# A change to a kernel

A Trainium2 kernel in raw Bass. Each change is traced through the code before it is run; then its result is given, and at the end why.

## The inputs

From the reference program:

~~~python
D_MODEL = 1024
BATCH = 1
SEQ = 1024
DEPTH = 1
D_MIX = D_MODEL
HEAD_DIM = 64
N_Q_HEADS = 8
N_KV_HEADS = 2
Q_PER_KV = N_Q_HEADS // N_KV_HEADS
D_ATTN = N_Q_HEADS * HEAD_DIM
D_CONV = D_MIX - D_ATTN
CONV_WIDTH = 31
WINDOW = 128
BLOCK = 128
N_BUCKETS = 32
MAX_EXACT = N_BUCKETS // 2
MAX_DISTANCE = 128
D_FF = int(math.ceil(8 * D_MODEL / 3 / 256) * 256)
EPS = 1e-6
D_Q = N_Q_HEADS * HEAD_DIM
D_KV = N_KV_HEADS * HEAD_DIM
D_IN = D_Q + 2 * D_KV + 2 * D_CONV
CHUNK = 64
Q_BLOCK = 128
MEM_LEN = 256
MLA_HEADS = 4
MLA_Q_RANK = 256
MLA_KV_RANK = 128
MLA_NOPE = 64
MLA_ROPE = 32
MLA_V = 128
ROPE_THETA = 10000.0
FOX_HEADS = 4
FOX_DIM = 64
CHK_HEADS = 4
CHK_DIM = 64
CHK_LEFT = 8
BAND = (CHK_LEFT + 1) * CHUNK
REL_MAX = 128
REL_SIZE = (CHUNK - 1) + REL_MAX + 1
A_WIDTH = MLA_HEADS * MLA_V
B_WIDTH = FOX_HEADS * FOX_DIM
C_WIDTH = CHK_HEADS * CHK_DIM
MIX_WIDTH = A_WIDTH + B_WIDTH + C_WIDTH
IN_WIDTH = sum(IN_SIZES)
CROSS_HEADS = 4
CROSS_DIM = 128
def setup_inputs(seed=0):
    out = dict(first_inputs(seed))
    for name, value in second_inputs(seed + 1).items():
        if name != "x":
            out[name + "_2"] = value
    return out
def setup_inputs(seed=0):
    import zlib
    import numpy as np
    out = dict(_drawn_inputs(seed))
    spreads = {}
    factors = {'attn_sinks': 8.0,
     'q_norm_2': 6.653,
     'norm_cross_2': 8.0,
     'norm_mem_2': 8.0,
     'norm_ffn_2': 2.757}
    for name, (base, spread) in spreads.items():
        noise = np.random.default_rng([zlib.crc32(name.encode()), seed]).standard_normal(out[name].shape)
        drawn = base * np.exp(spread * noise) if base else spread * noise
        out[name] = jnp.asarray(drawn.astype(out[name].dtype))
    for name, factor in factors.items():
        out[name] = (out[name] * factor).astype(out[name].dtype)
    return out
~~~

## The kernel

This version passes the check below. Parts that the changes do not touch are left out, as marked.

~~~python
import math
from contextlib import ExitStack
import numpy as np
import concourse.bass as bass
from concourse import mybir
F32 = mybir.dt.float32
F32R = mybir.dt.float32r
ACT = mybir.ActivationFunctionType
ALU = mybir.AluOpType
AX = mybir.AxisListType
S = 1024
D = 1024
NT = 8
# ... lines 14 to 19 left out
KB = 1024
RT = D ** -0.5
RING = 5
# ... lines 23 to 80 left out
def weight_chunks(I, t2):
    plan, first = [], {}
# ... lines 83 to 113 left out
        first[name] = len(plan)
# ... lines 115 to 140 left out
    first["chunk"] = len(plan)
# ... lines 142 to 155 left out
    first["uq"] = len(plan)
    uq = []
    for k in range(2):
        src = I["w_uq_2"][0][k * 128:(k + 1) * 128, :].rearrange("p (h c) -> p h c", h=4)
        for a, b, at in ((0, 96, 0), (80, 96, 96), (64, 80, 112)):
            uq.append((lambda s, k=k, at=at, n=b - a: s[:, 512 * k:512 * k + 512].rearrange(
                "p (h c) -> p h c", h=4)[:, :, at:at + n], src[:, :, a:b]))
    plan.append((1024, uq))
    plan.append((768, [(lambda s: s[:, 0:768], I["w_ukv_2"][0])]))
    first["wo"] = len(plan)
# ... lines 166 to 188 left out
def build(nc, ctx, I, out_dram):
    BASE = 16512
    off = {"stage": BASE, "wh": BASE + 8 * KB, "wl": BASE + (8 + 4 * RING) * KB}
    off["ah"] = off["wl"] + 4 * RING * KB
    off["al"] = off["ah"] + 32 * KB
    off["extra"] = SCRATCH + 128
    off["sg"] = off["al"] + 32 * KB
    off["big"] = off["sg"] + 4 * KB
    off["small"] = off["big"] + 88 * KB
    def sb(name, shape, at, dt=F32):
        return nc.alloc_sbuf_tensor_at(name, shape, dt, offset=at)
    def big(name, shape, kb, dt=F32):
        return sb(name, shape, off["big"] + int(kb * KB), dt)
    P = ctx.enter_context(nc.psum_tensor("P", [128, 8, 512], F32))
    PF = P[:, :, :].rearrange("p b n -> p (b n)")
    stage = [sb(f"stage{i}", [128, 1024], off["stage"] + 4 * KB * i) for i in range(2)]
    WH = [sb(f"wh{i}", [128, 1024], off["wh"] + 4 * KB * i, F32R) for i in range(RING)]
    WL = [sb(f"wl{i}", [128, 1024], off["wl"] + 4 * KB * i, F32R) for i in range(RING)]
    WS = [sb(f"ws{i}", [128, 1024], off["wl"] + 4 * KB * i) for i in range(RING)]
    stage += [sb("stage2", [128, 1024], off["sg"]), big("stage3", [128, 1024], 72)]
    AH = sb("ah", [128, 8, 1024], off["ah"], F32R)
    AL = sb("al", [128, 8, 1024], off["al"], F32R)
    SG = [sb(f"sg{i}", [128, 512], off["sg"] + 2 * KB * i) for i in range(2)]
    at = off["small"]
    smalls = {}
    for name, n in (("ident", 128), ("nhalf", 8), ("epsc", 8), ("sinks", 8), ("nsink", 8), ("warm", 8), ("stats", 480),
                    ("ra", 64), ("causal", 128), ("fbias", 1)):
        smalls[name] = sb(name, [128, n], at)
# ... lines 217 to 227 left out
    mm, tp, sc, pv = (signal(PE, "pe_" + n) for n in ("products", "transposes", "scores", "values"))
    wh, ah, cp, ex, sq, gl = (signal(AC, "act_" + n) for n in (
# ... lines 230 to 247 left out
    signals = [mm, tp, sc, pv, wh, ah, cp, ex, sq, gl, al, ev, xn, res, mx, sm, tap, zf, wd, wl, rs, ro, pz, ws, l_const,
# ... lines 249 to 265 left out
    plan, first = weight_chunks(I, t2_dram)
    lows_by_dve = {*range(1, 22), *range(first["chunk"], first["chunk"] + 4)}
# ... lines 268 to 311 left out
        for before in ring_before[user]:
# ... lines 313 to 335 left out
        before = slot_before[n]
# ... lines 337 to 344 left out
    def load_to(c):
        e = SP.e
        while loaded[0] < min(c + 1, len(plan)):
            n = loaded[0]
            if plan[n][1]:
                slot_free(SP, n)
            down_name, i = in_downs(n)
            if down_name and 28 <= i < 39:
                SP.wait_ge(l_t2[(i - 28) % 2], (down_name, i - 28))
            for dst, src in plan[n][1]:
                e.dma_start(dst(stage[place(n)]), src).then_inc(*l_stage[place(n)].up(n))
            loaded[0] += 1
    def send_to(c):
        e = AC.e
        while sent[0] < min(c + 1, len(plan)):
            n = sent[0]
            if in_sevens(n)[0] is None and in_downs(n)[0] is None:
                AC.wait_ge(l_stage[place(n)], n)
                ring_free(AC, (None, n))
                e.activation(WH[n % RING][:, 0:plan[n][0]], stage[place(n)][:, 0:plan[n][0]], ACT.Copy).then_inc(*wh.up(n))
            sent[0] += 1
    def low_half(port, n, sig):
        w = plan[n][0]
        port.wait_ge(wh, n)
        port.e.tensor_tensor(WL[n % RING][:, 0:w], stage[place(n)][:, 0:w], WH[n % RING][:, 0:w].bitcast(F32),
                             ALU.subtract).then_inc(*sig.up(n))
    def low_to(c):
        while lowered[0] < min(c + 1, len(plan)):
            n = lowered[0]
            if n not in lows_by_dve and in_sevens(n)[0] is None and in_downs(n)[0] is None:
                low_half(PL, n, wl)
            lowered[0] += 1
# ... lines 377 to 404 left out
    def transposed_hi(n, key, banks, t, k0, free=()):
        e = AC.e
        for g in range(0, n, 4):
# ... lines 408 to 411 left out
            e.activation(AH[:, k0 + g:k0 + g + w, 128 * t:128 * t + 128],
                         P[:, b, 0:128 * w].rearrange("p (k c) -> p k c", k=w), ACT.Copy).then_inc(*ah.up((key, g)))
    def transposed_lo(n, key, banks, t, k0):
        e = DV.e
        for g in range(0, n, 4):
            b, w = banks[g // 4], min(4, n - g)
            DV.wait_ge(ah, (key, g))
# ... lines 419 to 587 left out
    ALS = sb("als", [128, 8, 1024], off["al"])
# ... lines 589 to 600 left out
    class PairedPass(Pass):
# ... lines 602 to 638 left out
        def turn_act(self, u, banks):
# ... lines 640 to 643 left out
            for i, op in enumerate(("B11", "B21")):
                AC.wait_ge(cp, (self.name, op, u))
                AC.e.activation(self.part(op, u)[0], self.whole(op, u), ACT.Copy).then_inc(
                    *ah.up(((self.name, u), 4 * i)))
        def turn_dve(self, u, banks):
            for i, op in enumerate(("B11", "B21")):
                hi, lo = self.part(op, u)
                DV.wait_ge(ah, ((self.name, u), 4 * i))
                DV.e.tensor_tensor(lo, self.whole(op, u), hi.bitcast(F32), ALU.subtract).then_inc(
                    *al.up(((self.name, u), 4 * i)))
        def late_act(self, u):
            AC.wait_ge(tp, ((self.name, u + 4), 4))
            AC.wait_ge(mm, (self.name, 1, u + 4))
            AC.e.activation(self.part("B22", u)[0], self.bank(self.late_banks(u)[1]), ACT.Copy).then_inc(
                *ah.up((self.name, "B22", u)))
        def late_dve(self, u):
# ... lines 660 to 665 left out
            DV.wait_ge(ah, (self.name, "B22", u))
# ... lines 667 to 678 left out
        def upper_act(self, op, u):
# ... lines 680 to 684 left out
            AC.e.activation(self.part(op, u)[0], self.whole(op, u), ACT.Copy).then_inc(*ah.up((self.name, op, u)))
        def lower_dve(self, op, u):
            hi, lo = self.part(op, u)
            DV.wait_ge(ah, (self.name, op, u))
# ... lines 689 to 786 left out
    def input_loads():
# ... lines 788 to 796 left out
        load_to(0)
        row(2)
        load_to(1)
        for t in range(3, 8):
            row(t)
        load_to(2)
# ... lines 803 to 805 left out
        load_to(3)
# ... lines 807 to 830 left out
    def mixer1_loads():
        e = SP.e
        input_loads()
        load_to(first["kvq"] + 4)
# ... lines 835 to 838 left out
        load_to(first["mem_k"] + 2)
# ... lines 840 to 1112 left out
    def mixer1_pool():
        x_root(0)
        x_root(1)
        low_to(0)
        for t in range(2, 8):
            x_root(t)
        low_to(4)
# ... lines 1120 to 1127 left out
    MH = sb("mh", [128, 8, 256], off["ah"] + 16 * KB, F32R)
    ML = sb("ml", [128, 8, 256], off["al"] + 16 * KB, F32R)
    mem_sq = sb("mem_sq", [128, 1024], off["ah"] + 16 * KB)
    memx = [sb(f"memx{i}", [128, 1024], off["ah"] + (24 + 4 * i) * KB) for i in range(2)]
    gmem = sb("gmem", [128, 1024], off["al"] + 24 * KB)
    xk_out = sb("xk_out", [128, 4, 256], off["al"] + 28 * KB)
    xv_out = sb("xv_out", [128, 2, 512], off["ah"] + 24 * KB)
# ... lines 1135 to 1169 left out
    def mem_loads():
# ... lines 1171 to 1175 left out
        load_to(first["out"] + 1)
# ... lines 1177 to 1180 left out
    def swa_pe():
# ... lines 1182 to 1204 left out
        def values(i):
            n, g = swa[i]
            nb, b = swa_width(i) // 128, 5 + n % 2
            if g == 0:
                claim(b, ev, ("swa_o", n))
            PE.wait_ge(*((ev if swa_on_dve(i) else cp), ("swa_pt", i)))
            for gg in range(2):
                PE.wait_ge(cp, ("v1", gg))
            for j in range(2):
                h = 2 * g + j
                for kb in range(nb):
                    ins = e.matmul(P[:, b, 64 * h:64 * h + 64], pt1[i % 2][:, nb * j + kb, :],
                                   v1[:, n + 1 - nb + kb, 64 * (g // 2):64 * (g // 2) + 64], start=kb == 0,
                                   stop=kb == nb - 1)
            ins.then_inc(*pv.up(("swa", i)))
# ... lines 1220 to 1257 left out
        for i in range(N1 + 3):
# ... lines 1259 to 1262 left out
            if i >= 3:
                values(i - 3)
# ... lines 1265 to 1283 left out
    def swa_act():
        e = AC.e
        def turned(i):
# ... lines 1287 to 1304 left out
        for i in range(N1 + 3):
            if 2 <= i <= N1 + 1:
                turned(i - 2)
# ... lines 1308 to 1323 left out
            if 8 <= i <= 11:
# ... lines 1325 to 1327 left out
                e.activation(MH[:, 4 * g:4 * g + 4, 128 * k:128 * k + 128],
                             P[:, SWA_BANK["mem", k, g], :].rearrange("p (k c) -> p k c", k=4), ACT.Copy).then_inc(*ah.up(("mem", k, g)))
# ... lines 1330 to 1341 left out
    def swa_dve():
        e = DV.e
        def turned(i):
# ... lines 1345 to 1398 left out
        for i in range(N1 + 3):
# ... lines 1400 to 1403 left out
            if 9 <= i <= 12:
                k, g = (i - 9) // 2, (i - 9) % 2
                DV.wait_ge(ah, ("mem", k, g))
# ... lines 1407 to 1412 left out
            if 2 <= i <= N1 + 1:
                turned(i - 2)
# ... lines 1415 to 1432 left out
    def swa_pool():
        for i in range(N1 + 3):
# ... lines 1435 to 1437 left out
            if i in SEND_AT and i >= 20:
                low_to(SEND_AT[i])
# ... lines 1440 to 1457 left out
    def z_act(th, c):
# ... lines 1459 to 1467 left out
        AC.e.activation(ZH[:, c, cs], ZS[c][:, :], ACT.Copy).then_inc(*ah.up(("z", th, c)))
    def z_dve(th, c):
        cs = slice(512 * th, 512 * th + 512)
        DV.wait_ge(ah, ("z", th, c))
# ... lines 1472 to 1500 left out
    def pw_act():
        e = AC.e
        for th in range(2):
            for m in range(4):
                AC.wait_ge(mm, ("pw", th, m))
                AC.wait_ge(l_kv, "all")
                e.activation(AH[:, 4 + m, 512 * th:512 * th + 512], P[:, PW_BANKS[th][m], :], ACT.Copy).then_inc(
                    *ah.up(("pw", th, m)))
# ... lines 1509 to 1515 left out
    def pw_dve():
        e = DV.e
        for th in range(2):
            for m in range(4):
                cs = slice(512 * th, 512 * th + 512)
                DV.wait_ge(ah, ("pw", th, m))
# ... lines 1522 to 1528 left out
    def pw_pool():
        low_to(first["out"])
        PL.ends("mixer1")
        low_to(first["out"] + 1)
# ... lines 1533 to 1537 left out
    def wo_began(port):
        after(port, "mla")
        stored(port, "ffn1")
    def co_began(port):
        after(port, "cross")
        stored(port, "wo")
# ... lines 1544 to 1666 left out
    class LoadedPass(PairedPass):
        def early_loads(self):
            e = SP.e
            after(SP, "xq")
            stored(SP, "wo")
# ... lines 1672 to 1735 left out
    wo_pass = Pass("wo", 0, h2, None, I["norm_cross_2"][0], h3, wo_began)
    co_pass = LoadedPass("co", 1, h3, None, I["norm_ffn_2"][0], h4, co_began)
    final_pass = DownPass("final", 0, h4, None, I["final_norm_2"], None, down_began("final"))
    def rows_loads(ps, ahead):
        ps.start_loads()
        load_to(ahead)
# ... lines 1742 to 1763 left out
    def rows_pool(ps, base, n, following):
        low_to(base + n - 1)
# ... lines 1766 to 1794 left out
    def wo_ready(j, p, t):
        k = WO_ORDERS[j][p]
        return [(al, (("mla" if k < 4 else "fox" if k < 6 else "chunk", t), 0))]
    def wo_order(j, p):
        return WO_ORDERS[j][p]
    def co_ready(j, p, t):
        return [(al, (("cross", t), 0))]
# ... lines 1802 to 1807 left out
    SB = big("sb", [128, 4, 512], 76)
# ... lines 1809 to 1814 left out
    ES = {u: sb(f"es{i}", [128, 512], off["extra"] + 2 * KB * i) for i, u in enumerate(EARLY_SUMS)}
    ES[2, "S2"] = ES[0, "S2"]
    class Ffn:
        last = NF - 1
        third_lows = ((2, "S2"), (2, "S3"), (2, "S1"))
        def __init__(self, weights, turned, ps):
            self.name, self.turned, self.ps = ps.name, turned, ps
# ... lines 1822 to 1838 left out
        def sp(self):
            name, D = self.name, self.down
            SP.wait_ge(res, (self.turned.name, NT - 1))
            load_to(self.up + 39)
            SP.wait_ge(tp, ((self.turned.name, NT - 1), 4))
            for u in range(4):
                self.load_row(u)
            for u in range(len(DOWN)):
                load_to(D + self.piece_of(u))
# ... lines 1848 to 1858 left out
            else:
                for i, t in enumerate(ORDER[4:]):
                    self.ps.load(t)
                    if i < 2:
                        load_to(D + DOWN_PIECES + i)
                load_to(D + DOWN_PIECES + 3)
# ... lines 1865 to 1890 left out
        def product(self, m, op):
# ... lines 1892 to 1901 left out
            if m < 2:
                for r in self.turned.operand(MOVING[op]):
# ... lines 1904 to 1910 left out
        def pe(self):
            T = self.turned
# ... lines 1913 to 1962 left out
        def upper(self, u):
# ... lines 1964 to 1972 left out
            AC.e.activation(hi, src, ACT.Copy).then_inc(*wh.up((self.name, (m, op))))
# ... lines 1974 to 2005 left out
        def act(self):
            T = self.turned
# ... lines 2008 to 2103 left out
        def down_upper(self, u):
# ... lines 2105 to 2112 left out
            AC.e.activation(self.rows_place(u)[0], RF[b][:, :], ACT.Copy).then_inc(*ah.up((self.name, "split", u)))
# ... lines 2114 to 2121 left out
            AC.e.activation(self.weight_place(u)[0], self.weight_whole(u), ACT.Copy).then_inc(
                *wh.up((self.name, "d", u)))
# ... lines 2124 to 2136 left out
        def lower_dve(self, m, op):
# ... lines 2138 to 2140 left out
            DV.wait_ge(wh, (self.name, (m, op)))
# ... lines 2142 to 2195 left out
        def dve(self):
            T = self.turned
# ... lines 2198 to 2292 left out
        def down_lower(self, u):
            self.weight_sum(u + 1)
            hi, lo = self.rows_place(u)
            DV.wait_ge(ah, (self.name, "split", u))
# ... lines 2297 to 2299 left out
            DV.wait_ge(wh, (self.name, "d", u))
# ... lines 2301 to 2387 left out
        def lower(self, m, op):
# ... lines 2389 to 2391 left out
            PL.wait_ge(wh, (self.name, (m, op)))
            PL.e.tensor_tensor(lo, src, hi.bitcast(F32), ALU.subtract).then_inc(*wl.up((self.name, (m, op))))
        def first_units_pool(self):
            self.turned.began(PL)
# ... lines 2396 to 2424 left out
        def pool(self):
            T = self.turned
# ... lines 2427 to 2476 left out
    class Heads:
# ... lines 2478 to 2480 left out
        biased, paired = False, False
        def pt(self, x, g, w):
            return self.turned[x % 2][:, g:g + w, :]
        def at(self, x):
            return x // 4, x % 4
        def view(self, x):
            a, b = self.width(x // 4)
            W, p = b - a, self.pairs[x % len(self.pairs)][0]
            if self.kind == "chunk" and W > 512:
# ... lines 2490 to 2495 left out
        def steps(self):
            return self.n + (4 if self.paired else 3)
        def ended(self, it):
            x = it - (4 if self.paired else 3)
            return x // 4 if x >= 0 and x % 4 == 3 else None
        def pair_values_pe(self, x):
            (i, h), nb, k0 = self.at(x), self.view(x)[0] // 128, self.width(x // 4)[0] // 128
            claim(6, cp, (self.kind, "pair", x))
            for y in (x - 1, x):
                for g in range(0, nb, 4):
                    PE.wait_ge(ev if self.turns_by_dve(y, g) else cp, (self.kind, "pt", y, g))
            for kb in range(nb):
                for y in range(2):
                    ins = PE.e.matmul(P[64 * y:64 * y + 64, 6, 0:128], self.v(h - 1 + y, k0 + kb),
                                      self.pt(x - 1 + y, kb, 1)[:, 0, :], start=kb == 0, stop=kb == nb - 1)
            ins.then_inc(*pv.up((self.kind, x)))
        def pair_copy_act(self, x):
# ... lines 2513 to 2515 left out
            AC.e.activation(self.pairs_out[x // 2 % 2][:, :], P[:, 6, 0:128], ACT.Copy).then_inc(
                *cp.up((self.kind, "pair", x)))
        def pair_turn_pe(self, x):
# ... lines 2519 to 2522 left out
            PE.e.transpose(P[:, 7, 64 * h - 64:64 * h + 64], self.pairs_out[x // 2 % 2][:, :], ident[:, :]).then_inc(
                *tp.up((self.kind, "pair", x)))
        def pe(self):
            e = PE.e
            freed = mx if self.biased else ex
            for it in range(self.steps()):
# ... lines 2529 to 2545 left out
                if 2 <= it <= self.n + 1:
                    x = it - 2
                    nb = self.view(x)[0] // 128
                    for g in range(0, nb, 4):
                        b, w = turn_bank((self.kind, x, g)), min(4, nb - g)
                        claim(b, ev if self.turns_by_dve(x, g) else cp, (self.kind, "pt", x, g))
# ... lines 2552 to 2556 left out
                if self.paired and it >= 5 and it % 2:
                    self.pair_turn_pe(it - 4)
                if self.paired and it >= 4 and it % 2 == 0 and it - 3 < self.n:
                    self.pair_values_pe(it - 3)
                if it >= 3 and not self.paired:
# ... lines 2562 to 2566 left out
                    for g in range(0, nb, 4):
                        PE.wait_ge(ev if self.turns_by_dve(x, g) else cp, (self.kind, "pt", x, g))
                    for kb in range(nb):
                        ins = e.matmul(P[:, b, self.dv * h:self.dv * h + self.dv], self.pt(x, kb, 1)[:, 0, :],
# ... lines 2571 to 2576 left out
            if self.kind != "mla":
# ... lines 2578 to 2585 left out
        def copy_turned(self, port, x):
            nb = self.view(x)[0] // 128
            for g in range(0, nb, 4):
# ... lines 2589 to 2592 left out
                if self.paired and x >= 3:
                    port.wait_ge(pv, (self.kind, (x - 3) | 1))
                elif x >= 2 and not self.paired:
                    port.wait_ge(pv, (self.kind, x - 2))
                dst = self.pt(x, g, w)
                src = P[:, turn_at[(self.kind, x, g)], 0:128 * w].rearrange("p (k c) -> p k c", c=128)
                if port is DV:
                    port.e.tensor_copy(dst, src).then_inc(*ev.up((self.kind, "pt", x, g)))
                else:
                    port.e.activation(dst, src, ACT.Copy).then_inc(*cp.up((self.kind, "pt", x, g)))
        def last_turn(self, x):
            return tp, (self.kind, x, 4 * ((self.view(x)[0] // 128 - 1) // 4))
        def act(self):
            e = AC.e
            self.began(AC)
            for it in range(self.steps()):
                self.filling_act(it)
                if self.paired and it >= 5 and it % 2:
# ... lines 2611 to 2613 left out
                if it < self.n:
# ... lines 2615 to 2617 left out
                    if self.biased:
# ... lines 2619 to 2623 left out
                    e.activation(dst, dst if self.biased else src, ACT.Exp, bias=head_cols(it)[0],
                                 scale=-1.0 if self.biased else 1.0, accum_out=head_rows(i)[0][:, h:h + 1]).then_inc(*ex.up((self.kind, it)))
                if self.ended(it) is not None:
                    self.square(self.ended(it))
                if it in self.sends:
                    send_to(self.sends[it])
# ... lines 2630 to 2633 left out
        def square(self, i):
            s, n = group_cols(i)[0], self.nh * self.dv
# ... lines 2636 to 2640 left out
        def dve(self):
            e = DV.e
            self.began(DV)
            for it in range(self.steps()):
# ... lines 2645 to 2649 left out
                if self.ended(it) is not None:
                    i = self.ended(it)
                    b = 7 if self.paired else 6 + i % 2
# ... lines 2653 to 2656 left out
                    DV.wait_ge(*((tp, (self.kind, "pair", 4 * i + 3)) if self.paired else (pv, (self.kind, 4 * i + 3))))
                    self.out_free(i)
                    e.tensor_tensor(self.outs[i % len(self.outs)][:, :].rearrange("p (h d) -> p h d", h=self.nh),
                                    P[:, b, 0:self.nh * self.dv].rearrange("p (h d) -> p h d", h=self.nh),
                                    rden.unsqueeze(2).to_broadcast([128, self.nh, self.dv]),
# ... lines 2662 to 2683 left out
        def pool(self):
            for i in range(NT):
                self.roots(i)
            PL.ends(self.kind)
        def roots(self, i):
            s, v, r = group_cols(i)
            inverse_rms(s, epsc[:, 0:1], v, r, (self.kind, i), (sq, (self.kind, i)))
# ... lines 2691 to 2702 left out
    gout = sb("gout", [128, 1024], off["sg"])
    fqs = big("fqs", [128, 4, 1024], 70.5, F32R)
    fk1 = big("fk1", [128, 4, 1024], 16, F32R)
    fk2 = [sb(f"fk2_{i}", [128, 1024], off["extra"] + 4 * KB * i, F32R) for i in range(3)] + [big("fk2_3", [128, 1024], 4, F32R)]
    fb = sb("fb", [128, 4, 1024], off["al"])
# ... lines 2708 to 2735 left out
    def chunk_sp():
        e = SP.e
        load_to(first["cv"] + 1)
# ... lines 2739 to 2744 left out
        load_to(first["fv"] + 2)
    def chunk_in_pe():
        for th in (1, 0):
            for i, (key, m) in enumerate(CHUNK_BANKS):
                columns_group(key, m, th, first["chunk"] + i, chunk_bank(key, m, th), (al, (key, m, th)),
# ... lines 2750 to 2757 left out
    def chunk_in_act():
        e = AC.e
        c = first["chunk"]
        def queries(m, th):
# ... lines 2762 to 2766 left out
            ins.then_inc(*ah.up(("cq", m, th)))
        def keys(m, th):
# ... lines 2769 to 2775 left out
            ins.then_inc(*ah.up(("ck", m, th)))
# ... lines 2777 to 2797 left out
    def chunk_in_dve():
        e = DV.e
        def queries(m, th):
            DV.wait_ge(ah, ("cq", m, th))
# ... lines 2802 to 2808 left out
        def keys(m, th):
            DV.wait_ge(ah, ("ck", m, th))
# ... lines 2811 to 2813 left out
                    cs = slice(512 * th, 512 * th + 512)
                    ins = e.tensor_tensor(ck2[64 * o_:64 * o_ + 64, 2 * m + s_, cs], P[64 * s_:64 * s_ + 64, chunk_bank("ck", m, th), :],
                                          ck1[64 * s_:64 * s_ + 64, 2 * m + s_, cs].bitcast(F32), ALU.subtract)
            ins.then_inc(*al.up(("ck", m, th)))
        low_by_dve_to(first["chunk"] + 3)
        for turn in ffn1_pass.last_turns:
            ffn1_pass.turn_dve(*turn)
        DV.ends("cq")
        for th in (1, 0):
            for m in range(2):
                queries(m, th)
            for m in range(2):
                keys(m, th)
        DV.wait_ge(l_b2, "all")
        e.memset(b2[0:64, :, 576:640], -NEG)
        e.memset(b2[64:128, :, 0:64], -NEG).then_inc(*zf.up("b2"))
        DV.ends("chunk_in")
    def chunk_in_pool():
        low_to(first["chunk"] + 3)
        PL.ends("cq")
        low_to(first["chunk"] + 8)
        PL.ends("chunk_in")
# ... lines 2836 to 2847 stand in the diff
            return max(0, 128 * i - 512), 128 * i + 128
        def q(self, h, i):
            return cqs[:, h, 128 * i:128 * i + 128]
        def k(self, h, a, b):
            return [ck1[:, h, a:b], ck2[:, h, a:b]]
        def v(self, h, kb):
            return cv[:, kb, 64 * h:64 * h + 64]
        def inputs_ready(self, port, it):
            if it in (3, 7):
                port.wait_ge(cp, ("cv", CV_EARLY - 1 if it == 3 else NT - 1))
            if it:
                return
            for m in range(2):
                for th in range(2):
                    port.wait_ge(al, ("cq", m, th))
                    port.wait_ge(al, ("ck", m, th))
        def began(self, port):
            after(port, "chunk_in")
        def maximum(self, x):
            W, _, src = self.view(x)
            dst, bias = self.probs[x % 3][:, 0:W], b2[:, x % 4, 640 - W:640]
            if W > 512:
                dst, bias = (v_.rearrange("p (a n) -> p a n", a=2) for v_ in (dst, bias))
            DV.wait_ge(sc, (self.kind, x))
            DV.wait_ge(zf, "b2")
            self.negated_maximum(x, src, dst, bias)
        def junk(self, i):
            return yc[:, i, :]
        def out_free(self, i):
            if i >= 1:
                DV.wait_ge(xn, ("chunk", i - 1))
        def later_pe(self, it):
            if CV_EARLY + it < NT:
                token_group("cv", first["cv"], 4, 256, cv_bank, cp, "ffn1", tiles=(CV_EARLY + it,))
        def filling_act(self, it):
            if CV_EARLY <= CV_EARLY + it - 1 < NT:
                cv_copy_act(CV_EARLY + it - 1)
# ... lines 2885 to 2892 stand in the diff
                if i < 2:
                    low_to(self.sends[3 + 3 * i])
                self.roots(i)
            PL.ends(self.kind)
    chunked = Chunked()
    tt_ring = [big(f"tt_{i}", [128, 512], 56 + 2 * i) for i in range(2)]
    ropek = big("ropek", [128, 8, 64], 60)
    gq = big("gq", [128, 384], 86.5)
    fl = big("fl", [4, 1024], 0)
    ident_r = sb("ident_r", [128, 128], off["extra"] + 14 * KB, F32R)
    causal_r = sb("causal_r", [128, 128], off["extra"] + 14 * KB + 512, F32R)
    z1 = big("z1", [4, 1024], 56)
    def narrow_bank(t):
        return (2 * t - 1) % 8 if t else 0
    def narrow_turn_bank(t):
        return (2 * t + 2) % 8
    def narrow_cols(t):
        at = 378 + 6 * (t % 4)
        return col(at, 2), col(at + 2, 2), col(at + 4, 2)
    def fv_bank(t):
        return (1 + t) % 8
    FOX_LATER = (("fq", 0), ("fq", 1), ("fk", 0), ("fk", 1))
# ... lines 2915 to 2918 left out
    def fox_queries_act(m, th):
# ... lines 2920 to 2923 left out
        ins.then_inc(*ah.up(("fq", m, th)))
    def fox_keys_act(m, th, s_):
# ... lines 2926 to 2929 left out
        ins.then_inc(*ah.up(("fk", m, th, s_)))
    def fox_queries_dve(m, th):
        cs = slice(512 * th, 512 * th + 512)
        DV.wait_ge(ah, ("fq", m, th))
# ... lines 2934 to 2938 left out
    def fox_keys_dve(m, th, s_):
        cs = slice(512 * th, 512 * th + 512)
        DV.wait_ge(ah, ("fk", m, th, 1))
        for o_ in range(2):
            ins = DV.e.tensor_tensor(fk2[2 * m + s_][64 * o_:64 * o_ + 64, cs],
                                     P[64 * s_:64 * s_ + 64, fqk_bank("fk", m, th), :],
                                     fk1[64 * s_:64 * s_ + 64, 2 * m + s_, cs].bitcast(F32), ALU.subtract)
        ins.then_inc(*al.up(("fk", m, th, s_)))
    def fox_later_pe(j, ks):
        name, m = FOX_LATER[j]
        columns_part(name, m, 1, fqk_piece(name, m), fqk_bank(name, m, 1),
                     (al, (name, m, 1) if name == "fq" else (name, m, 1, 1)), rows_of("ffn1", 1), ks)
    def narrow_sp():
        e = SP.e
        after(SP, "chunk")
        e.dma_start(ropek[:, :, :], I["c_ropek"]).then_inc(*l_nar.up("ropek"))
        e.dma_start(gq[:, 0:256], I["q_norm_2"][0].partition_broadcast(128)).then_inc(*l_nar.up("gq"))
        e.dma_start(gq[:, 256:384], I["kv_norm_2"][0].partition_broadcast(128)).then_inc(*l_nar.up("gk"))
        e.dma_start(fbias[0:4, :], I["f_bias_2"][0].rearrange("(n a) -> n a", a=1)).then_inc(*l_nar.up("fbias"))
        e.dma_start(causal[:, :], I["c_causal"]).then_inc(*l_nar.up("all"))
        load_to(first["fqk"] + 3)
        SP.wait_ge(sm, "cum")
        e.dma_start(f_dram, z1[:, :]).then_inc(*l_fb.up("rows"))
        load_to(first["uq"] + 1)
# ... lines 2963 to 2974 stand in the diff
            claim(b, al, ("nar", t))
            PE.wait_ge(ev, ("nar", t))
            PE.wait_ge(zf, "tt")
            for j in range(4):
                ins = PE.e.transpose(P[:, b, 128 * j:128 * j + 128], tt_ring[t % 2][:, 128 * j:128 * j + 128], ident[:, :])
            ins.then_inc(*tp.up(("nar", t)))
        def values(t, piece):
            b, c = fv_bank(t), first["fv"] + piece
            if piece == 0:
                claim(b, cp, ("fv", t))
            PE.wait_ge(*lows(c))
            for ii in range(4):
                p, cs = 4 * piece + ii, slice(256 * ii, 256 * ii + 256)
                ins = mm3(P[:, b, 0:256], AH[:, p, 128 * t:128 * t + 128], AL[:, p, 128 * t:128 * t + 128],
                          WH[c % RING][:, cs], WL[c % RING][:, cs], p == 0, p == 7)
            if piece:
                ins.then_inc(*mm.up(("fv", t)))
        token_group("nar", first["narrow"], 2, 420, narrow_bank, ev, "ffn1", lambda t: turn(t - 1) if t else None)
        for t in range(4):
            values(t, 0)
        turn(NT - 1)
        PE.ends("narrow")
        for t in range(4):
            values(t, 1)
        for t in range(4, NT):
            values(t, 0)
            values(t, 1)
# ... lines 3002 to 3008 left out
    def narrow_act():
        e = AC.e
        after(AC, "chunk")
        def turned(t):
            b, cs = narrow_turn_bank(t), slice(128 * t, 128 * t + 128)
            AC.wait_ge(tp, ("nar", t))
            e.activation(CH[:, :, cs], P[:, b, 0:384].rearrange("p (k c) -> p k c", k=3), ACT.Copy).then_inc(
                *ah.up(("nar", t)))
            e.activation(kpe[64:96, cs], P[64:96, b, 384:512], ACT.Copy)
            e.activation(fl[0:4, cs], P[0:4, b, 384:512], ACT.Copy).then_inc(*cp.up(("nar", t)))
        for t in range(NT):
# ... lines 3020 to 3025 left out
            if t:
                turned(t - 1)
        send_to(first["fv"] + 1)
        turned(NT - 1)
# ... lines 3030 to 3044 left out
        send_to(first["uq"])
# ... lines 3046 to 3050 left out
    def narrow_dve():
        e = DV.e
        after(DV, "chunk")
# ... lines 3054 to 3056 left out
        def turned(t):
            b, cs = narrow_turn_bank(t), slice(128 * t, 128 * t + 128)
            DV.wait_ge(ah, ("nar", t))
# ... lines 3060 to 3062 left out
        for t in range(NT):
# ... lines 3064 to 3083 left out
            if t:
                turned(t - 1)
        turned(NT - 1)
        DV.ends("narrow")
        after(DV, "narrow")
        e.tensor_scalar(fl[:, :], fl[:, :], fbias[0:4, 0:1], None, ALU.add).then_inc(*sm.up("logit"))
        DV.wait_ge(sm, "logit")
        e.scalar_tensor_tensor(z1[:, :], fl[:, :], -1.0, fl[:, :], ALU.mult, ALU.max).then_inc(*sm.up("abs"))
        DV.wait_ge(ex, "ln")
        e.scalar_tensor_tensor(fl[:, :], fl[:, :], 0.0, z1[:, :], ALU.min, ALU.subtract).then_inc(*sm.up("log_f"))
        DV.wait_ge(sm, "log_f")
        e.memset(z1[:, :], 1.0).then_inc(*zf.up("z1"))
        DV.wait_ge(zf, "z1")
        e.tensor_tensor_scan(z1[:, :], z1[:, :], fl[:, :], 0.0, ALU.mult, ALU.add).then_inc(*sm.up("cum"))
        for m in range(2):
            fox_queries_dve(m, 0)
        for m in range(2):
            for s_ in range(2):
                fox_keys_dve(m, 0, s_)
        DV.ends("fqk")
        fox_queries_dve(0, 1)
    def narrow_pool():
        for t in range(NT):
            _, v, r = narrow_cols(t)
            inverse_root(v, r, ("nar", t), (sm, ("nar_v", t)))
        PL.ends("narrow")
# ... lines 3110 to 3126 stand in the diff
            return fqs[:, h, 128 * i:128 * i + 128]
        def k(self, h, a, b):
            return [fk1[:, h, a:b], fk2[h][:, a:b]]
        def v(self, h, kb):
            return fv[:, kb, 64 * h:64 * h + 64]
        def inputs_ready(self, port, it):
            if it in (0, 16):
                for m in range(2):
                    port.wait_ge(al, ("fq", m, it // 16))
                    port.wait_ge(al, ("fk", m, it // 16, 1))
            if it == 0:
                port.wait_ge(cp, "causal")
                port.wait_ge(cp, ("fv", NT - 1))
        def mask_on_pe(self, x):
            return self.kind == "fox" and x < 16
        def began(self, port):
            after(port, "fqk")
        def maximum(self, x):
            W, _, src = self.view(x)
            DV.wait_ge(l_nar, "all")
            DV.wait_ge(sc, (self.kind, x))
            if not self.mask_on_pe(x):
# ... lines 3149 to 3157 left out
            if it < 9:
                fox_later_pe(1 + it // 3, range(3 * (it % 3), min(8, 3 * (it % 3) + 3)))
        def filling_act(self, it):
            if it == 3:
                fox_queries_act(1, 1)
            if it in (6, 7, 9, 10):
                fox_keys_act(it // 3 - 2, 1, it % 3)
        def filling_dve(self, it):
            if it == 3:
                fox_queries_dve(1, 1)
            if it in (7, 8, 10, 11):
                fox_keys_dve((it - 1) // 3 - 2, 1, (it - 1) % 3)
        def junk(self, i):
            return self.squares[i % 2][:, :]
        def turn_key(self, it):
            if it >= 9 and it % 4 == 1 and (it - 9) // 4 < NT:
                return self, (it - 9) // 4
            if self.kind == "fox" and (it == 0 or it > 0 and it % 4 == 3) and (it + 1) // 4 < NT:
                return chunked, (it + 1) // 4
            return None, 0
        def turns_by_dve(self, x, g):
# ... lines 3179 to 3187 stand in the diff
            if who:
                n, key, banks = self.turn_args(who, i)
                src = yc[:, i, :] if who is chunked else self.outs[i % 2]
                transposes(src, n, key, banks, (xn, (who.kind, i)))
        def later_act(self, it):
            who, i = self.turn_key(it)
            if who:
# ... lines 3195 to 3202 stand in the diff
            who, i = self.turn_key(it)
            if who:
# ... lines 3205 to 3213 stand in the diff
    mq = big("mq", [128, 4, 1024], 56)
    mk = big("mk", [128, 4, 1024], 72)
    mv_ = big("mv", [128, 8, 512], 8)
    ropeq = big("ropeq", [128, 1024], 4)
    rtmp = [big(f"rtmp{i}", [128, 512], 28 + 2 * i) for i in range(2)]
    MS = 96 ** -0.5
    def mla_sp():
        SP.wait_ge(sc, ("fox", 4 * NT - 1))
        SP.e.dma_start(ropeq[64:128, :], I["c_ropeq"]).then_inc(*l_rq.up("all"))
        load_to(first["wo"] + 6)
    MLA_LATER = [("mq", 0), ("mk", 0), ("mk", 1), ("mq", 1), ("mk", 2), ("mk", 3), ("mq", 2), ("mv", 4), ("mv", 5), ("mq", 3),
                 ("mv", 6), ("mv", 7)]
    ROPES = [(h, th) for th in range(2) for h in range(4)]
    def mla_bank(name, x, th):
        if th:
            return 1 if name == "mq" else 3
        return x if name == "mq" else x + 4
    def mla_queries_pe(h, th):
        c = first["uq"]
        b, cs = mla_bank("mq", h, th), slice(512 * th, 512 * th + 512)
        claim(b, ev, ("mq", h, th))
# ... lines 3235 to 3241 left out
    def mla_keys_pe(h, th):
        c = first["uq"] + 1
# ... lines 3244 to 3248 left out
    def mla_values_pe(t):
        c = first["uq"] + 1
# ... lines 3251 to 3274 left out
    def mla_in_act():
        after(AC, "fox")
# ... lines 3277 to 3289 left out
        e.scalar_tensor_tensor(rtmp[n % 2][64:96, :], P[96:128, b, :], MS, ropeq[96:128, cs], ALU.mult,
                               ALU.mult).then_inc(*ev.up(("mq", h, th)))
    def mla_key_rope_dve(h, th):
        cs = slice(512 * th, 512 * th + 512)
        DV.e.tensor_copy(mk[64:96, h, cs], kpe[64:96, cs]).then_inc(*ev.up(("mk_pe", h, th)))
    def mla_in_dve():
        after(DV, "fox")
        DV.wait_ge(cp, ("nar", NT - 1))
        for h in range(4):
            mla_key_rope_dve(h, 0)
            mla_rope_dve(h, 0)
        DV.ends("mla_in")
    def mla_rope_pool(h, th):
        o = mq[64:96, h, 512 * th:512 * th + 512]
        PL.wait_ge(ev, ("mq", h, th))
        PL.e.tensor_tensor(o, o, rtmp[ROPES.index((h, th)) % 2][64:96, :], ALU.add).then_inc(*ro.up((h, th)))
    def mla_in_pool():
        mla_rope_pool(0, 0)
        PL.wait_ge(ro, (0, 0))
        PL.ends("mla_in")
        for h in range(1, 4):
# ... lines 3311 to 3323 stand in the diff
            return mq[0:96, h, 128 * i:128 * i + 128]
        def k(self, h, a, b):
            return [mk[0:96, h, a:b]]
        def v(self, h, kb):
            return mv_[:, kb, 128 * h:128 * h + 128]
        def inputs_ready(self, port, it):
            if it < 4:
                port.wait_ge(ro, (it, 0))
                port.wait_ge(ev, ("mk_pe", it, 0))
                port.wait_ge(cp, ("mk", it, 0))
            if it == 3:
                port.wait_ge(cp, ("mv", 3))
            if it == 16:
                port.wait_ge(ro, (3, 1))
                port.wait_ge(ev, ("mk_pe", 3, 1))
                port.wait_ge(cp, ("mk", 3, 1))
                port.wait_ge(cp, ("mv", 7))
        def filling_pe(self, it):
            if it < len(MLA_LATER):
                name, x = MLA_LATER[it]
                if name == "mv":
                    mla_values_pe(x)
                else:
                    (mla_queries_pe if name == "mq" else mla_keys_pe)(x, 1)
        def filling_act(self, it):
            if 1 <= it <= len(MLA_LATER):
                name, x = MLA_LATER[it - 1]
                mla_copy_act(name, x, 1)
        def filling_dve(self, it):
            if it in (1, 4, 7, 10):
                mla_rope_dve(it // 3, 1)
            if it in (11, 12, 13, 14):
                mla_key_rope_dve(it - 11, 1)
        def junk(self, i):
            return self.squares[i // 4][:, :]
        def pool(self):
            for h in range(2):
                mla_rope_pool(h, 1)
            PL.wait_ge(ro, (1, 1))
            self.roots(0)
            PL.wait_ge(rs, (self.kind, 0))
            mla_rope_pool(2, 1)
            PL.wait_ge(ro, (2, 1))
            self.roots(1)
            PL.wait_ge(rs, (self.kind, 1))
# ... lines 3369 to 3378 stand in the diff
            after(port, "mla_in")
        def mask(self, x, W, src):
            DV.e.memset(src[0:64, W - 64:W], NEG).then_inc(*zf.up(("mla", x)))
            DV.wait_ge(zf, ("mla", x))
    latent = Latent()
    xq = big("xq", [128, 4, 1024], 16)
    xk = big("xk", [128, 4, 256], 48)
    xv = big("xv", [128, 2, 512], 52)
    XQ_ORDER = ((0, 0), (1, 0), (2, 0), (0, 1), (1, 1), (2, 1), (3, 0), (3, 1))
    def xq_bank(m, th):
        return ((0, 0), (3, 1), (2, 4), (3, 5))[m][th]
    def xq_sp():
        e = SP.e
        after(SP, "wo")
        SP.wait_ge(tp, (("wo", NT - 1), 4))
        SP.wait_ge(l_kv, "all")
        e.dma_start(xk[:, :, :].rearrange("p a b -> p (a b)"), kv_dram[0]).then_inc(*l_xkv.up("k"))
        e.dma_start(xv[:, :, :].rearrange("p a b -> p (a b)"), kv_dram[1]).then_inc(*l_xkv.up("all"))
        load_to(first["co"] + 3)
        co_pass.early_loads()
        load_to(first["ffn2"] + 1)
    def xq_pe():
        c = first["xq"]
        behind = {(0, 0): wo_pass.last_turns[:1], (1, 0): wo_pass.last_turns[1:]}
        for m, th in XQ_ORDER:
            columns_group("xq", m, th, c + m, xq_bank(m, th), (cp, ("xq", m, th)), rows_of("wo", th))
# ... lines 3405 to 3407 left out
    def xq_act():
        e = AC.e
        c = first["xq"]
        def queries(m, th):
            AC.wait_ge(mm, ("xq", m, th))
            after(AC, "wo")
            e.activation(xq[:, m, 512 * th:512 * th + 512], P[:, xq_bank(m, th), :], ACT.Copy,
                         scale=128 ** -0.5).then_inc(*cp.up(("xq", m, th)))
        send_to(c + 2)
        queries(0, 0)
        wo_pass.turn_act(*wo_pass.last_turns[0])
        queries(1, 0)
        for turn in wo_pass.last_turns[1:]:
            wo_pass.turn_act(*turn)
        queries(2, 0)
        send_to(c + 3)
        queries(0, 1)
        queries(1, 1)
        send_to(c + 5)
        queries(2, 1)
        queries(3, 0)
        queries(3, 1)
        AC.ends("xq")
    def xq_dve():
        for turn in wo_pass.last_turns:
            wo_pass.turn_dve(*turn)
        DV.ends("xq")
    def xq_pool():
# ... lines 3436 to 3442 stand in the diff
        probs = [big(f"p5_{i}", [128, 256], i) for i in range(3)]
        turned = [big(f"pt5_{i}", [128, 2, 128], 3 + i) for i in range(2)]
        outs = [big(f"o5_{i}", [128, 512], 6 + 2 * i) for i in range(2)]
        sends = {3: first["co"] + 2, 6: first["co"] + 3}
        def width(self, i):
            return 0, 256
        def q(self, h, i):
            return xq[:, h, 128 * i:128 * i + 128]
        def k(self, h, a, b):
            return [xk[:, h, a:b]]
        def v(self, h, kb):
            return xv[:, kb, 128 * h:128 * h + 128]
        def inputs_ready(self, port, it):
            if it % 16 < 4:
                port.wait_ge(cp, ("xq", it % 4, it // 16))
            if it == 0:
                port.wait_ge(l_xkv, "all")
        def began(self, port):
            after(port, "xq")
            stored(port, "wo")
        def square(self, i):
# ... lines 3464 to 3468 left out
        def later_pe(self, it):
            who, i = self.turn_key(it)
            if who:
                transposes(self.outs[i % 2], 4, ("cross", i), (6 + i % 2,), (ev, ("cross", "o", i)))
        def later_act(self, it):
            who, i = self.turn_key(it)
            if who:
                transposed_hi(4, ("cross", i), (6 + i % 2,), i, 0)
        def later_dve(self, it):
            pass
        def turned_dve(self, it):
            who, i = self.turn_key(it)
            if who:
                transposed_lo(4, ("cross", i), (6 + i % 2,), i, 0)
        def pool(self):
            low_to(first["co"] + 3)
            PL.ends("cross")
    cross = Cross()
    def tensor_program():
# ... lines 3488 to 3494 left out
        chunked.pe()
        narrow_pe()
        fox.pe()
        mla_in_pe()
        latent.pe()
        rows_pe(wo_pass, first["wo"], WO_ORDERS, wo_order, wo_ready, latent.last_turn_pe)
        PE.ends("wo")
        xq_pe()
        cross.pe()
# ... lines 3504 to 3506 left out
    def scalar_program():
# ... lines 3508 to 3513 left out
        chunked.act()
        narrow_act()
        fox.act()
        mla_in_act()
        latent.act()
        rows_act(wo_pass, first["wo"], 8, lambda: send_to(first["xq"] + 1))
        xq_act()
        cross.act()
        rows_act(co_pass, first["co"], 4, ffn2.first_units_act)
        ffn2.act()
    def vector_program():
# ... lines 3525 to 3530 left out
        chunked.dve()
        narrow_dve()
        fox.dve()
# ... lines 3534 to 3537 left out
        cross.dve()
        rows_dve(co_pass)
        ffn2.dve()
    def pool_program():
# ... lines 3542 to 3547 left out
        chunked.pool()
        narrow_pool()
        fox.pool()
        mla_in_pool()
        latent.pool()
        rows_pool(wo_pass, first["wo"], 8, lambda: low_to(first["xq"] + 1))
        xq_pool()
        cross.pool()
        rows_pool(co_pass, first["co"], 4, ffn2.first_units_pool)
        ffn2.pool()
    def sync_program():
# ... lines 3559 to 3572 left out
        for name in ("out", "ffn1", "wo", "co"):
# ... lines 3574 to 3631 left out
~~~

## The check

Each version is built for the chip and then run in the instruction-level simulator with its race detector on. The run must end, and the outputs must be finite and agree with the reference within bounds. A version can fail by a data race, a semaphore race, a deadlock, NaN or inf, wrong values, a read of memory that it has not written, or a refusal by the build. The simulator fills memory that was never written with NaN and refuses most reads of bytes that still belong to an earlier tile.

## Change 1, to the kernel above

~~~diff
--- before.py
+++ after.py
@@ -2836,12 +2836,7 @@
     class Chunked(Heads):
         kind, dv, biased = "chunk", 64, True
         probs = [big(f"s2_{i}", [128, 640], 50 + 2.5 * i) for i in range(3)]
-        paired = True
-        turned = [big(f"pt2_{i}", [128, 5, 128], 57.5 + 2.5 * i) for i in range(2)] + [
-            sb("pt2_2", [128, 5, 128], off["extra"])]
-        pairs_out = [sb(f"po2_{i}", [128, 128], off["extra"] + 3 * KB + 512 * i) for i in range(2)]
-        def pt(self, x, g, w):
-            return self.turned[x % 3][:, g:g + w, :]
+        turned = [big(f"pt2_{i}", [128, 5, 128], 57.5 + 2.5 * i) for i in range(2)]
         outs = [big("o2", [128, 256], 86.5)]
         sends = {3: first["narrow"] + 3, 6: first["fv"]}
         def width(self, i):
@@ -2885,8 +2880,8 @@
         def later_act(self, it):
             pass
         def later_dve(self, it):
-            if it >= 8 and it % 4 == 0:
-                i = (it - 8) // 4
+            if it >= 7 and it % 4 == 3:
+                i = (it - 7) // 4
                 self.scaled(i, yc[:, i, :], gout[:, 768:1024])
         def pool(self):
             for i in range(NT):
@@ -2963,12 +2958,11 @@
         SP.wait_ge(l_fb, "rows")
         for th in range(2):
             if th:
-                load_to(first["wo"] + 2)
+                load_to(first["wo"] + 1)
             SP.wait_ge(mm, ("fk", 1, th))
             for h in range(4):
                 e.dma_start(fb[:, h, 512 * th:512 * th + 512],
                             f_dram[h, 512 * th:512 * th + 512].partition_broadcast(128)).then_inc(*l_fb.up((th, h)))
-        load_to(first["wo"] + 4)
     def narrow_pe():
         def turn(t):
             b = narrow_turn_bank(t)
@@ -3110,17 +3104,19 @@
         low_to(first["uq"])
         PL.ends("fqk")
     class Fox(Heads):
-        kind, dv, biased = "fox", 64, True
+        kind, dv, biased, paired = "fox", 64, True, True
         probs = [sb(f"p3_{i}", [128, 1024], off["ah"] + 4 * KB * i) for i in range(3)]
-        turned = [[sb(f"pt3_0{i}", [128, 4, 128], off["ah"] + 12 * KB + 2 * KB * i) for i in range(2)],
-                  [sb("pt3_10", [128, 4, 128], off["extra"] + 12 * KB), big("pt3_11", [128, 4, 128], 56)]]
+        turned = [[sb("pt3_00", [128, 4, 128], off["ah"] + 12 * KB), sb("pt3_01", [128, 4, 128], off["extra"] + 12 * KB)],
+                  [sb("pt3_10", [128, 4, 128], off["ah"] + 14 * KB), big("pt3_11", [128, 4, 128], 56)],
+                  [sb(f"pt3_2{g}", [128, 4, 128], off["wh"] + (12 + 2 * g) * KB) for g in range(2)]]
+        pairs_out = [big(f"po3_{i}", [128, 128], 86.5 + i / 2) for i in range(2)]
         outs = [big(f"o3_{i}", [128, 256], 58 + i) for i in range(2)]
         squares = [big(f"sq3_{i}", [128, 256], 60 + i) for i in range(2)]
-        sends = {1: first["uq"] + 1, 5: first["wo"], 12: first["wo"] + 1, 17: first["wo"] + 2}
+        sends = {1: first["uq"] + 1}
         gain = (512, 768)
         k0 = 4
         def pt(self, x, g, w):
-            return self.turned[x % 2][g // 4][:, g % 4:g % 4 + w, :]
+            return self.turned[x % len(self.turned)][g // 4][:, g % 4:g % 4 + w, :]
         def width(self, i):
             return 0, 128 * i + 128
         def q(self, h, i):
@@ -3179,9 +3175,7 @@
             return x >= 16 and (x + g // 4) % 2
         def turn_args(self, who, i):
             n = who.nh * who.dv // 128
-            if who is chunked:
-                return n, ("chunk", i), (6 + i % 2,)
-            return n, (self.kind, i), (6 + i % 2,)
+            return n, (who.kind, i), (6 if self.paired else 6 + i % 2,)
         def later_pe(self, it):
             self.filling_pe(it)
             who, i = self.turn_key(it)
@@ -3195,8 +3189,8 @@
                 n, key, banks = self.turn_args(who, i)
                 transposed_hi(n, key, banks, i, 6 if who is chunked else self.k0)
         def later_dve(self, it):
-            if it >= 7 and it % 4 == 3 and (it - 7) // 4 < NT:
-                i = (it - 7) // 4
+            i = (it - 8 if self.paired else it - 7) // 4
+            if it >= 7 and it % 4 == (0 if self.paired else 3) and i < NT:
                 self.scaled(i, self.outs[i % 2][:, :], gout[:, self.gain[0]:self.gain[1]])
         def turned_dve(self, it):
             self.filling_dve(it)
@@ -3205,9 +3199,8 @@
                 n, key, banks = self.turn_args(who, i)
                 transposed_lo(n, key, banks, i, 6 if who is chunked else self.k0)
         def pool(self):
+            low_to(first["uq"] + 1)
             for i in range(NT):
-                for c in sorted(self.sends.values())[i:i + 1] if i < 3 else sorted(self.sends.values())[3:]:
-                    low_to(c)
                 self.roots(i)
             PL.ends(self.kind)
     fox = Fox()
@@ -3311,13 +3304,13 @@
             mla_rope_pool(h, 0)
         PL.wait_ge(ro, (3, 0))
     class Latent(Fox):
-        kind, dv, biased = "mla", 128, False
+        kind, dv, biased, paired = "mla", 128, False, False
         maximum, turns_by_dve, before_last_turn = Heads.maximum, Heads.turns_by_dve, Heads.before_last_turn
         probs = [sb(f"p4_{i}", [128, 1024], off["extra"] + 4 * KB * i) for i in range(3)]
         turned = [[big(f"pt4_{i}{g}", [128, 4, 128], (24, 32)[g] + 2 * i) for g in range(2)] for i in range(2)]
         outs = [sb("o4_0", [128, 512], off["extra"] + 12 * KB), sb("o4_1", [128, 512], off["sg"] + 2 * KB)]
         squares = [sb("sq4_0", [128, 512], off["al"] + 2 * KB), big("sq4_1", [128, 512], 52)]
-        sends = {13: first["wo"] + 3, 16: first["wo"] + 4}
+        sends = {14: first["wo"], 17: first["wo"] + 1, 19: first["wo"] + 2, 21: first["wo"] + 3, 23: first["wo"] + 4}
         gain = (0, 512)
         k0 = 0
         def q(self, h, i):
@@ -3369,10 +3362,12 @@
             mla_rope_pool(3, 1)
             PL.wait_ge(ro, (3, 1))
             self.roots(2)
+            low_to(first["wo"] + 1)
+            self.roots(3)
             low_to(first["wo"] + 3)
-            self.roots(3)
+            self.roots(4)
             low_to(first["wo"] + 4)
-            for i in range(4, NT):
+            for i in range(5, NT):
                 self.roots(i)
             PL.ends(self.kind)
         def began(self, port):
@@ -3436,7 +3431,7 @@
         low_to(first["co"] + 1)
         PL.ends("xq")
     class Cross(Fox):
-        kind, dv, biased = "cross", 128, False
+        kind, dv, biased, paired = "cross", 128, False, False
         pairs = ((0,), (1,), (2,), (3,))
         pt, maximum, turns_by_dve, before_last_turn = Heads.pt, Heads.maximum, Heads.turns_by_dve, Heads.before_last_turn
         filling_act, mask_on_pe = Heads.filling_act, Heads.mask_on_pe
~~~

### Trace

1. The hunks in order.
 - Chunked loses `paired`, its third `turned` buffer, `pairs_out` and its `pt`.
 - Its `later_dve` now runs at `it % 4 == 3`.
 - `narrow_sp` loads only to `wo+1` before the second half of `fb`, and its final load to `wo+4` goes.
 - Fox gains `paired`, a third `turned` entry in `off["wh"] + (12 + 2g) KB` and `pairs_out` at big 86.5. `pt3_01` and `pt3_10` exchange addresses (`ah+14 KB`, `extra+12 KB`). Its sends shrink to `uq+1`.
 - `turn_args` uses bank 6 when paired, `later_dve` shifts by one step when paired, and `pool` lowers `uq+1` first.
 - Latent sends `wo` to `wo+4` at 14, 17, 19, 21 and 23, and its pool lowers them between roots. Latent and Cross set `paired` False.

2. Chunked without pairing. `Heads.pt` indexes `self.turned[x % 2]`, and two buffers remain. For an unpaired class `copy_turned` waits `pv` of `x - 2`, which releases the buffer that x reuses. The group ends at `it - 3`, so `ended` gives i=0 at it=6, and `later_dve` at it=7 computes i=0. At the last trip, steps are 35 if n is 32, ended at 34 gives i=7; the scaling at it=35 would be past the loop. The passing paired form had the same one-step lag (ended at 7, scaling at 8, steps 36). The tail after the loop is left out, so nothing is concluded against it.

3. Loads. The four stages mean `wo+1` needs `uq-1` consumed, and that chunk is an `fqk` piece already split for the products of `fk`. The load therefore asks for less than before. `mla_sp` still reaches `wo+6`, after the `ropeq` load, and needs `wo+2` sent at Latent's trip 19. Nothing printed in Latent's scores waits for those later loads. No cycle shows.

4. Latent sends and pool. `low_to(wo+1)` needs ACT trip 17; `roots(3)` needs the square of i=3, made at trip 18. `low_to(wo+3)` needs trip 21, before the square of i=4 at 22. `low_to(wo+4)` needs trip 23, before i=5 at 26. Each lowering comes ahead of the root it delays, so the pool is not the cause of a cycle.

5. The third Fox buffer lies in ring slot 3 of WH (12 to 16 KB of 4 KB slots). Which chunk sits there? Five chunks live in the ring during Fox: `fqk+1` to `fqk+3`, `uq` and `uq+1`. Only the slot of `fqk+1`, next used by `wo`, would be idle from trip 3, once `fox_queries_act(1, 1)` has read its product. The chunk indices that decide `n % 5` are in left-out lines, so this stays undecided. The delay of `wo` to Latent's trip 14 fits that slot.

6. `pairs_out` at big 86.5 to 87.5 covers the former `gq` and `o2`. `gq` spans 86.5 to 88 and serves the narrow stage; `o2` serves Chunked. Fox begins after `fqk`, itself after narrow, so those uses are finished. `fqs` at 70.5 is 16 KB and ends at 86.5, so it only touches the edge.

7. The exchange of addresses. `AH` is `[128, 8, 1024]` in 4-byte elements, so each k takes 4 KB per partition. Byte `ah+12 KB` is `AH[:, 3, 0:512]` and byte `ah+14 KB` is `AH[:, 3, 512:1024]`. Is the upper half dead when Fox starts? `fox_later_pe` calls `columns_part(..., rows_of("ffn1", 1), ks)`, which is th=1: tokens 512 to 1023. The filler runs while `it < 9`, with `range(3 * (it % 3), min(8, 3 * (it % 3) + 3))`. Trips 0 to 2 do ("fq", 1), trips 3 to 5 do ("fk", 0), trips 6 to 8 do ("fk", 1). Each group covers all eight k, with index 3 in trips 1, 4 and 7. The columns 512 to 1023 are live through trip 8.

8. The other placements agree with that. `p3_i` starts at a 4 KB multiple, and for x below 16 a width is at most 512, so only `AH[:, k, 0:512]` is written. The old `pt3_01` at `ah+14 KB` was reached only for g=4, which needs more than four blocks, hence x of 16 or more. The old `pt3_10`, used from x=1, was outside AH.

9. First writes under the new layout. `pt` takes `self.turned[x % len(self.turned)][g // 4]`, with length 3. For x=1, g=0, i=0, the block count is 1 and the destination is `pt3_10[:, 0:1, :]`, 512 bytes at `ah+14 KB`, that is `AH[:, 3, 512:640]`. PE transposes x=1 at trip 3 (`x = it - 2`), and `copy_turned` writes it once `tp` arrives. For x=4 (i=1, two blocks) it writes `AH[:, 3, 512:768]` after trip 6. Then the k=3 terms of ("fk", 0) at trip 4 and of ("fk", 1) at trip 7 take transposed probabilities as the high half, with the old AL low half.

10. Is there a wait that keeps the copy off until trip 8? `copy_turned` waits `pv` only when `x >= 3`, for `(x - 3) | 1`; x=1 gets none there. Its hidden lines 2589 to 2592 could hold the `tp` wait, but PE cannot run trip 8 before the copy: `pair_values_pe(1)` at trip 4 waits `cp` of ("pt", 1, 0). The overwrite therefore always precedes the trip 7 reads.

11. Race or ordered? At trip 4 `pair_values_pe` makes PE wait for the x=1 copy. If `later_pe` stands after it in the loop, the k=3 read is ordered behind the write and merely reads wrong bytes. At trip 7 `pair_turn_pe(3)` needs the pair copy of ACT trip 7, which follows the x=4 copy if that runs in ACT trip 6. The position of `later_pe` is left out; were it before the pair values, trip 4 would be a race. The tail position is the more natural, since `later_pe` also issues the closing transposes.

12. Effect. `fk1` and `fk2` for tokens 512 to 639 at least lose one eighth of their contraction, replaced by numbers up to 1. All four Fox heads get wrong keys in the tile, and query tiles from i=4 use them. The values stay finite, since probabilities are written data, and the gain on the Fox part carries the error into the output.

13. Weighing: the overwrite of live `AH[:, 3, 512:640]` is certain on every schedule; a race is possible only by the unseen position of a call; the ring slot stays open. The forecast is finite but wrong outputs, a data race being the next most likely first report.

Verdict before the run: it gives wrong values (chance of passing: 7 in 100).

### Result

The version read memory that it had not written, or went out of bounds.

~~~text
RuntimeError: Attempt to read data for sbuf tensor ah_68 (id: 25) accessed memory that's potentially conflicting with
  - pt3_10_240 (line 199, 
~~~

## Trying a fix

Steps 7 and 9 found this fault: the conflicting tile `pt3_10` lies in `ah` at 14 KB, over columns that `fox_later_pe` still reads. The message is cut after `line 199`. Only the exchange of `pt3_01` and `pt3_10` set it off, so their old addresses suffice.

~~~diff
--- before.py
+++ after.py
@@ -3107,6 +3107,6 @@
         kind, dv, biased, paired = "fox", 64, True, True
         probs = [sb(f"p3_{i}", [128, 1024], off["ah"] + 4 * KB * i) for i in range(3)]
-        turned = [[sb("pt3_00", [128, 4, 128], off["ah"] + 12 * KB), sb("pt3_01", [128, 4, 128], off["extra"] + 12 * KB)],
-                  [sb("pt3_10", [128, 4, 128], off["ah"] + 14 * KB), big("pt3_11", [128, 4, 128], 56)],
+        turned = [[sb("pt3_00", [128, 4, 128], off["ah"] + 12 * KB), sb("pt3_01", [128, 4, 128], off["ah"] + 14 * KB)],
+                  [sb("pt3_10", [128, 4, 128], off["extra"] + 12 * KB), big("pt3_11", [128, 4, 128], 56)],
                   [sb(f"pt3_2{g}", [128, 4, 128], off["wh"] + (12 + 2 * g) * KB) for g in range(2)]]
         pairs_out = [big(f"po3_{i}", [128, 128], 86.5 + i / 2) for i in range(2)]
~~~

`pt3_01` is written only for g=4, first at x=18, long after trip 8. `pt3_10` takes 12 to 14 KB of `extra`, between `fk2_2`, which ends at 12 KB, and `ident_r`, which starts at 14 KB. No space is added. The open risk is the third buffer in ring slot 3: it is safe only if `fqk+1` sits there, and the run stopped too early to test that. The late send of `wo` makes this likely, so a pass is expected. Chance of passing: 82 in 100.

The patched version passed the check.

The pass confirms that the exchanged addresses set off the refusal and that the old ones suffice. The patch cures the fault, adds no wait and gives up only the exchange; pairing, the third buffer and the later sends stay. No chip ran the patched version. "the run stopped too early to test that" is not shown, since the message gives no trip. That `fqk+1` holds slot 3 rests on left-out lines.

## Why change 1 failed

The rule that decides is the check's own: it "refuses most reads of bytes that still belong to an earlier tile", and ownership goes by the bytes. Before the change the buffer at `ah+14 KB` served only g=4, which needs x of at least 16, so the late products were past.

A chip would be harmed too, by the code's order: the ("fk", 1) product at trip 7 would take probabilities as activations. Not run.

The trace in hindsight. Steps 7 to 10 reached the cause: "The columns 512 to 1023 are live through trip 8", with x=1 writing them. Step 13 failed in the class: "The forecast is finite but wrong outputs". It followed the numbers to the output and assumed that the simulator would let the read through. The bytes read through `AH` had passed to another tensor, and the simulator refuses that before any comparison.

Step 12's "All four Fox heads get wrong keys" is too sure, and so is step 9 where it has the ("fk", 0) terms at trip 4 take probabilities. Only heads 2 and 3, from ("fk", 1) at trip 7, are certain; ("fk", 0) at trip 4 hangs on the position of `later_pe` that step 11 left open.

Step 3's "The four stages mean `wo+1` needs `uq-1` consumed" likely does not hold; `place` is left out. During Fox, `stage2` lies under `gout` (both at `off["sg"]`) and `stage3` (big 72 to 76) under `fqs` (70.5 to 86.5), which leaves two stages. With two, `wo+1` needs `uq+1`, which is sent at Fox trip 1 and lowered first by the pool, so its finding of no cycle stands. In Latent `stage3` lies under `mk` and `gout` is still in use, so by the same count the load of `wo+6` would need `wo+4`, sent at trip 23, and not `wo+2`.

Step 5 left the ring slot of `pt3_20` and `pt3_21` undecided. The patched version keeps that placement and passed. The race that step 11 considered concerned the same overwritten bytes, so the repair removes it as well.

To carry over. When a buffer placed by address over a larger live tensor is added, moved or indexed anew, work out which index first writes it and whether the covered slice is still read later. In this simulator most such reads are refused by tensor ownership, before wrong values can be compared.
